# A change to a kernel

A Trainium2 kernel in Tile for eight cores. Each change is traced through the code before it is run; then its result is given, and at the end why.

## The inputs

From the reference program:

~~~python
D_MODEL = 1024
BATCH = 1
SEQ = 256
DEPTH = 2
GRID_W = 64
CTX_LEN = 256
QBLK = 128
EPS = 1e-6
NEG_INF = -1e30
ROPE_DIM = 64
ROPE_BASE = 10000.0
N_MOD = 9
FFN_DIM = 2816
FFN_RES = 0.5
N_BRANCH = 3
DIFF_D = 64
DIFF_HEADS = D_MODEL // (2 * DIFF_D)
DIFF_V = 2 * DIFF_D
WIN_HEAD_DIM = 64
WIN_Q_HEADS = D_MODEL // WIN_HEAD_DIM
WIN_KV_HEADS = WIN_Q_HEADS // 4
WIN_GROUP = WIN_Q_HEADS // WIN_KV_HEADS
WINDOW = 128
WIN_SCALE = WIN_HEAD_DIM ** -0.5
MLA_HEADS = D_MODEL // 128
MLA_Q_RANK = 384
MLA_KV_RANK = 256
MLA_NOPE = 128
MLA_ROPE = ROPE_DIM
MLA_V = 128
MLA_SCALE = (MLA_NOPE + MLA_ROPE) ** -0.5
MIX_SPLITS = (
    DIFF_HEADS * 2 * DIFF_D,
    DIFF_HEADS * 2 * DIFF_D,
    DIFF_HEADS * DIFF_V,
    WIN_Q_HEADS * WIN_HEAD_DIM,
    WIN_KV_HEADS * WIN_HEAD_DIM,
    WIN_KV_HEADS * WIN_HEAD_DIM,
    MLA_Q_RANK,
    MLA_KV_RANK,
    MLA_ROPE,
    N_BRANCH * D_MODEL,
)
MIX_IN = sum(MIX_SPLITS)
_drawn_inputs = setup_float32
def setup_float32(seed: int = 0) -> dict:
    key = jax.random.key(0)
    ks = jax.random.split(key, 19)
    nrm = lambda k, shape, scale: scale * jax.random.normal(k, shape, jnp.float32)
    return {
        'x': nrm(ks[0], (BATCH, SEQ, D_MODEL), 1.0),
        'c': nrm(ks[1], (BATCH, D_MODEL), 1.0),
        'ctx': nrm(ks[2], (BATCH, CTX_LEN, D_MODEL), 1.0),
        'c_ctx': nrm(ks[3], (D_MODEL,), 1.0),
        'ada_w': nrm(ks[4], (DEPTH, D_MODEL, N_MOD * D_MODEL), 0.3 * D_MODEL ** -0.5),
        'ada_b': nrm(ks[5], (DEPTH, N_MOD * D_MODEL), 0.02),
        'norm_g': 1.0 + nrm(ks[6], (DEPTH, 6, D_MODEL), 0.02),
        'ffn_w_in': nrm(ks[7], (DEPTH, 2, D_MODEL, 2 * FFN_DIM), D_MODEL ** -0.5),
        'ffn_w_out': nrm(ks[8], (DEPTH, 2, FFN_DIM, D_MODEL), FFN_DIM ** -0.5),
        'mix_w_in': nrm(ks[9], (DEPTH, D_MODEL, MIX_IN), D_MODEL ** -0.5),
        'diff_lambda': nrm(ks[10], (DEPTH, 4, DIFF_D), 0.1),
        'diff_subln_g': 1.0 + nrm(ks[11], (DEPTH, DIFF_V), 0.02),
        'win_sink': nrm(ks[12], (DEPTH, WIN_Q_HEADS), 0.5),
        'mla_q_norm_g': 1.0 + nrm(ks[13], (DEPTH, MLA_Q_RANK), 0.02),
        'mla_kv_norm_g': 1.0 + nrm(ks[14], (DEPTH, MLA_KV_RANK), 0.02),
        'mla_w_uq': nrm(ks[15], (DEPTH, MLA_Q_RANK, MLA_HEADS * (MLA_NOPE + MLA_ROPE)), MLA_Q_RANK ** -0.5),
        'mla_w_ukv': nrm(ks[16], (DEPTH, MLA_KV_RANK, MLA_HEADS * (MLA_NOPE + MLA_V)), MLA_KV_RANK ** -0.5),
        'branch_w': nrm(ks[17], (DEPTH, N_BRANCH, D_MODEL, D_MODEL), D_MODEL ** -0.5),
        'mix_w_out': nrm(ks[18], (DEPTH, D_MODEL, D_MODEL), D_MODEL ** -0.5),
    }
def setup_float32(seed=0):
    import zlib
    import numpy as np
    out = dict(_drawn_inputs(seed))
    spreads = {}
    factors = {'norm_g': 5.389,
     'diff_lambda': 5.383,
     'diff_subln_g': 8.0,
     'win_sink': 8.0,
     'mla_q_norm_g': 8.0,
     'mla_kv_norm_g': 8.0}
    for name, (base, spread) in spreads.items():
        noise = np.random.default_rng([zlib.crc32(name.encode()), seed]).standard_normal(out[name].shape)
        drawn = base * np.exp(spread * noise) if base else spread * noise
        out[name] = jnp.asarray(drawn.astype(out[name].dtype))
    for name, factor in factors.items():
        out[name] = (out[name] * factor).astype(out[name].dtype)
    return out
def setup_inputs():
    return {k: jnp.asarray(v).astype(jnp.bfloat16) for k, v in setup_float32(0).items()}
~~~

## The kernel

This version passes the check below. Parts that the changes do not touch are left out, as marked.

~~~python
import math
import numpy as np
import concourse.bass as bass
from concourse import mybir
BF = mybir.dt.bfloat16
F16 = mybir.dt.float16
F32 = mybir.dt.float32
AF = mybir.ActivationFunctionType
ALU = mybir.AluOpType
AX = mybir.AxisListType
ALL = ("core_a", "core_b", "hbm")
NCORE = 8
G8 = [list(range(8))]
D = 1024
KB = 8
EPS = 1e-6
FF = 352
MT = [(0, 128), (128, 128), (256, 96)]
def input_shard_spec():
    return {
        "x": (None, ALL, None),
        "ctx": (None, ALL, None),
        "mla_w_uq": (None, None, ALL),
        "mla_w_ukv": (None, None, ALL),
        "branch_w": (None, None, None, ALL),
    }
# ... lines 27 to 46 left out
SWAP = [i ^ 16 for i in range(32)]
def kernel(tc, ins, outs):
    nc = tc.nc
    from contextlib import ExitStack
    with ExitStack() as st:
        _body(tc, nc, ins, outs[0], st)
def _body(tc, nc, ins, out, st):
    V, S, GP = nc.vector, nc.scalar, nc.gpsimd
    def nosync(after, before):
        tc.add_manual_dep(
            after.ins, before.ins.name,
            mybir.DependencyInfo(mybir.DependencyClass.NoSync, mybir.DependencyReason.DATA), reason="order")
    class InOrder:
        def __init__(self, eng):
            self.eng, self.last = eng, None
        def __getattr__(self, name):
            def f(*a, **k):
                i = getattr(self.eng, name)(*a, **k)
                if self.last is not None:
                    nosync(i, self.last)
                self.last = i
                return i
            return f
    PE = InOrder(nc.tensor)
    class After:
        def __init__(self, eng, ins):
            self.eng, self.first = eng, ins
        def __getattr__(self, name):
            def f(*a, **k):
                i = getattr(self.eng, name)(*a, **k)
                nosync(i, self.first)
                return i
            return f
# ... lines 80 to 83 left out
    wp = st.enter_context(tc.sbuf_pool(name="wp", bufs=2))
    ap_ = st.enter_context(tc.sbuf_pool(name="act", bufs=1))
    tmp = st.enter_context(tc.sbuf_pool(name="tmp", bufs=2))
    pbig = st.enter_context(tc.psum_pool(name="pbig", bufs=4))
# ... lines 88 to 91 left out
    sm0 = cst.tile([16, 128], BF, name="sm0")
    sy.dma_start(out=sm0[0:8, :], in_=ins["c"].rearrange("o (k p) -> (o k) p", p=128))
    idf = cst.tile([128, 128], F32, name="idf")
    S.dma_start(out=idf[:], in_=nc.inline_tensor(ident_np, name="c_ident")[:, :])
    S.dma_start(out=sm0[8:16, :], in_=ins["c_ctx"].rearrange("(k p) -> k p", p=128))
    xin = tmp.tile([64, D], BF, name="xin", tag="rpa2", bufs=1)
# ... lines 98 to 100 left out
    sm1 = cst.tile([96, 128], BF, name="sm1")
    sm2 = cst.tile([18, 128], BF, name="sm2")
    sm3 = cst.tile([12, 128], BF, name="sm3")
# ... lines 104 to 107 left out
    def wdma(o, i):
        ins_ = sy.dma_start(out=o, in_=i)
        if gate[0] is not None:
            tc.add_manual_dep(
# ... lines 112 to 114 left out
        if len(whist) >= depth[0]:
            tc.add_manual_dep(
# ... lines 117 to 121 left out
    def wdma_k(t, src, parts=2):
        n = 8 // parts
        for h in range(parts):
            wdma(t[:, n * h : n * h + n, :], src[:, n * h : n * h + n, :])
    def load_ada(l, b0, n, t):
        src = ins["ada_w"][l].rearrange("(k p) n -> p k n", p=128)
        wdma_k(t, src[:, :, bass.ds(pid * (n * 128) + b0 * 128, n * 128)], parts=2 if n < 6 else 4 if n < 9 else 8)
    ada0 = wp.tile([128, KB * 1216], BF, name="ada0", tag="wmix")
# ... lines 130 to 132 left out
    def load_bias(l, b0, n, r0):
        sy.dma_start(
            out=sm2[r0 : r0 + n, :],
            in_=ins["ada_b"][l, bass.ds(pid * (n * 128) + b0 * 128, n * 128)].rearrange("(i p) -> i p", p=128),
        )
# ... lines 138 to 141 left out
    def load_ffn(l, f):
        n = 4 if (l, f) == (0, 0) else 2
        win = wp.tile([128, KB, 2, FF], BF, name=f"win{l}{f}", tag="win")
        src = ins["ffn_w_in"][l, f].rearrange("(k p) (h j) -> p k h j", p=128, h=2)
        for h in range(2):
            wdma_k(win[:, :, h, :], src[:, :, h, bass.ds(pid * FF, FF)], n)
        if (l, f) == (1, 1):
            return win, None
        wout = wp.tile([128, 3, D], BF, name=f"wout{l}{f}", tag="wout")
        for k, (m0, M) in enumerate(MT):
            wdma(wout[0:M, k, :], ins["ffn_w_out"][l, f, bass.ds(pid * FF + m0, M), :])
        return win, wout
    wlast = {}
    def load_last_pair(t, r):
        src = ins["ffn_w_out"][1, 1, r * FF : r * FF + 256, :]
        for k in range(2):
            wdma(t[:, k, :], src[k * 128 : k * 128 + 128, :])
        wlast[r, 0], wlast[r, 1] = t[:, 0, :], t[:, 1, :]
    def load_last_rest(t, r):
        wdma(t[0:96, :], ins["ffn_w_out"][1, 1, r * FF + 256 : r * FF + 352, :])
        wlast[r, 2] = t[0:96, :]
    def load_last_a():
        t = wp.tile([128, KB * 1216], BF, name="wlast_m", tag="wmix")[:, 0 : 9 * D].rearrange("p (k n) -> p k n", k=9)
        for r in range(4):
            load_last_pair(t[:, 2 * r : 2 * r + 2, :], r)
        load_last_rest(t[:, 8, :], 0)
    def load_last_b():
        for i in range(2):
            t = wp.tile([128, 3, D], BF, name=f"wlast_o{i}", tag="wout")
            load_last_pair(t[:, 0:2, :], 4 + i)
            load_last_rest(t[:, 2, :], 1 + i)
        t = wp.tile([128, KB, 2, FF], BF, name="wlast_i", tag="win")
        t = t[:].rearrange("p k h j -> p (k h j)")[:, 0 : 5 * D].rearrange("p (k n) -> p k n", k=5)
        load_last_pair(t[:, 0:2, :], 6)
        y = ap_.tile([128, 2, D], BF, name="wlast_y", tag="Y1", bufs=1)
# ... lines 177 to 179 left out
        y = ap_.tile([128, 2, D], BF, name="wlast_p", tag="P1", bufs=1)
# ... lines 181 to 188 left out
    cosT = cst.tile([128, 256], F32, name="cosT")
    wdma(o=cosT[:], i=nc.inline_tensor(cos_np, name="c_cos")[:, :])
    sinT = cst.tile([128, 256], F32, name="sinT")
    wdma(o=sinT[:], i=nc.inline_tensor(sin_np, name="c_sin")[:, :])
    maskT = cst.tile([128, 2, 128], F32, name="maskT")
    wdma(o=maskT[:], i=nc.inline_tensor(mask_np, name="c_mask")[:, :, :])
    oneh = cst.tile([128, 8], F32, name="oneh")
# ... lines 196 to 199 left out
    dl = cst.tile([128, 512], BF, name="dl")
    wdma(o=dl[:], i=ins["diff_lambda"].rearrange("l a d -> (l a d)").partition_broadcast(128))
    sink = cst.tile([128, 2, 2], BF, name="sink")
    for l in range(2):
        wdma(o=sink[:, l, :], i=ins["win_sink"][l, bass.ds(pid * 2, 2)].partition_broadcast(128))
    NW = 1216
    def load_mix(l):
        w = wp.tile([128, KB, NW], BF, name=f"wmix{l}", tag="wmix")
        src = ins["mix_w_in"][l].rearrange("(k p) n -> p k n", p=128)
        def ld(dst, width, base, off):
            wdma_k(w[:, :, dst : dst + width], src[:, :, bass.ds(off + base, width)])
# ... lines 211 to 220 left out
        uq = wp.tile([128, 3, 192], BF, name=f"uq{l}", tag="uq")
        wdma(uq[:], ins["mla_w_uq"][l].rearrange("(k p) n -> p k n", p=128))
        ukv = wp.tile([128, 2, 256], BF, name=f"ukv{l}", tag="ukv")
# ... lines 224 to 227 left out
    def load_mix2(l):
        bw = wp.tile([128, 3, KB, 128], BF, name=f"bw{l}", tag="bw", bufs=1)
        for b in range(3):
            wdma_k(bw[:, b, :, :], ins["branch_w"][l, b].rearrange("(k p) n -> p k n", p=128))
        wo = wp.tile([128, KB, D], BF, name=f"wo{l}", tag="wo", bufs=1)
        wdma_k(wo[:], ins["mix_w_out"][l].rearrange("(k p) n -> p k n", p=128), 4)
        return bw, wo
# ... lines 235 to 237 left out
    def batch_b():
        depth[0] = 2
        mixw2[0] = load_mix2(0)
        ffn_w[0, 1] = load_ffn(0, 1)
        adaw[1] = wp.tile([128, KB * 1216], BF, name="ada1", tag="wmix")[:, 0 : KB * 1152].rearrange(
            "p (k n) -> p k n", k=KB)
        load_ada(1, 0, 9, adaw[1])
        ffn_w[1, 0] = load_ffn(1, 0)
        depth[0] = 1
        mixw[1] = load_mix(1)
        depth[0] = 2
        mixw2[1] = load_mix2(1)
    def batch_c():
        ffn_w[1, 1] = load_ffn(1, 1)
        load_last_a()
    identh = cst.tile([128, 128], F16, name="identh")
    V.tensor_copy(identh[:], idf[:])
    identb = cst.tile([128, 128], BF, name="identb")
    V.tensor_copy(identb[:], idf[:])
    onesb = cst.tile([128, 128], BF, name="onesb")
    V.memset(onesb[:], 1.0)
    onesd = cst.tile([128, 128], BF, name="onesd")
    V.memset(onesd[:], 1.0 / D)
    onesf = cst.tile([128, 128], F32, name="onesf")
    V.memset(onesf[:], 1.0)
    p0 = ptp.tile([128, 16], BF, name="p0", tag="tp")
    PE.transpose(p0[:], sm0[:], identb[0:16, 0:16])
    cT = p0[:].rearrange("p (s k) -> p s k", s=2)
    th = tmp.tile([128, 2, KB], F32, name="th_c", tag="thc")
# ... lines 267 to 270 left out
    sc = tmp.tile([128, 2, KB], F32, name="sc", tag="scc")
    silu = cst.tile([128, 2, 2, KB], F16, name="silu")
# ... lines 273 to 276 left out
    def exchange(dst, src, stream, **kind):
        n0 = len(nc.cur_bb.bb.instructions)
        def new():
            return [
                i for i in nc.cur_bb.bb.instructions[n0:]
                if isinstance(i, mybir.InstRemoteDMABroadcastHostgenTriggerAnt)]
        with tc.collective(replica_groups=G8, shared_outs=[dst], sems=1, stream=stream) as cc:
            ready = new()
            if len(triggers) >= 2:
                for i in ready:
                    tc.add_manual_dep(
# ... lines 288 to 293 left out
    def ag(dst, src, pat="R p f -> S p R f", stream=None):
        exchange(dst, src, stream, repeat=pat)
    def a2a(dst, src, pat="R p S f -> S p R f", stream=None):
        exchange(dst, src, stream, rearrange=pat)
    mods = {}
    def ada_part(l, adat, m0, n, r0, pe_after=None, v_after=None):
        ps = ppj.tile([128, n, 4], F32, name=f"ada_ps{l}{m0}", tag="pj")
        for i in range(n):
            for k in range(KB):
# ... lines 303 to 305 left out
                )
                if pe_after is not None and i == 0 and k == 0:
                    nosync(m_, pe_after)
        own = cst.tile([128, n, 2], F32, name=f"own{l}{m0}")
        hi = tmp.tile([128, n, 2], F32, name=f"adhi{l}{m0}", tag=f"adhi{m0}")
        v_ = V.tensor_tensor(
            hi[:], ps[:, :, 0:2], s2[:, r0 : r0 + n].unsqueeze(2).to_broadcast([128, n, 2]), ALU.add)
        if v_after is not None:
            nosync(v_, v_after)
        V.tensor_tensor(own[:], ps[:, :, 2:4], hi[:], ALU.add)
        g = cst.tile([128, n * KB, 2], F32, name=f"mods{l}{m0}")
# ... lines 317 to 320 left out
    def mk_coef(l, which, parts="AG"):
        shift, scale, gate = 3 * which, 3 * which + 1, 3 * which + 2
        if "A" in parts:
            A = cst.tile([128, KB, 2], F32, name=f"A{l}{which}")
# ... lines 325 to 328 left out
        if "G" in parts:
            Gt = cst.tile([128, KB, 2], F32, name=f"G{l}{which}")
# ... lines 331 to 334 left out
    epsT = cst.tile([128, 1], F32, name="epsT")
    V.memset(epsT[:], EPS)
    def rsqrt(src, shape, name):
        v = tmp.tile(shape, F32, name=name + "v", tag=f"rv{shape[1:]}")
        S.activation(v[:], src, AF.Ln, bias=epsT[:])
        r = tmp.tile(shape, F32, name=name + "r", tag=f"rr{shape[1:]}")
        S.activation(r[:], v[:], AF.Exp, scale=-0.5)
        return r
    def bc_t(a):
        return a.unsqueeze(2).to_broadcast([128, KB, 32])
    def bc_k(a):
        return a.unsqueeze(1).to_broadcast([128, KB, 32])
    def sumsq(src, nm):
        sq = tmp.tile([128, KB, 32], BF, name=nm + "sq", tag="sq")
        S.activation(sq[:], src, AF.Square)
        return sq
    def sumsq_mm(sq, nm):
        ps = ppj.tile([128, 32], F32, name=nm + "ss", tag="pj")
        for k in range(KB):
            PE.matmul(ps[:], lhsT=onesd[:], rhs=sq[:, k, :], start=(k == 0), stop=(k == KB - 1))
        return ps
    xres = {}
    hg_op = []
    def pre_norm(s, l, which, nm):
        xr = xres[s]
        sq = sumsq(xr[:], nm + "p")
        A, Sh, _ = coef[l, which]
        xa = tmp.tile([128, KB, 32], F32, name=nm + "xa", tag="xa")
        hg_op.append(V.tensor_tensor(xa[:], xr[:], bc_t(A[:, :, s]), ALU.mult))
        yield
        ss = sumsq_mm(sq, nm + "p")
        rs = rsqrt(ss[:], [128, 32], nm + "pr")
        V.tensor_tensor(xa[:], xa[:], bc_k(rs[:]), ALU.mult)
        hg_op.append(hgather(s, xa, Sh, nm))
    def hgather(s, xa, Sh, nm):
        g = ap_.tile([128, KB, 256], F16, name=nm + "hg", tag=f"hg{s}", bufs=1)
        hm = tmp.tile([128, KB, 32], F16, name=nm + "hm", tag="hm")
        gs = g[:].rearrange("p k (r t) -> p k r t", r=8)
        n = KB if s == 1 else 4
        for h in range(0, KB, n):
            k = slice(h, h + n)
            i = V.tensor_tensor(
                hm[:, k, :], xa[:, k, :], Sh[:, k, s].unsqueeze(2).to_broadcast([128, n, 32]), ALU.add)
            ag(gs[:, k], hm[:, k, :], "R p k t -> S p k R t", stream=f"g{s}{h}")
        hg[s] = g
        return i
    def post_norm(s, l, which, P, nm):
        if which == 1:
            Y = tmp.tile([128, 8, 32], F16, name=nm + "Y", tag=f"Mg{s}", bufs=1)
            a2a(Y[:], P[:].rearrange("p (s t) -> p s t", s=8), stream=f"y{s}")
            yield
            ps = ppj.tile([128, KB, 32], F32, name=nm + "ys", tag="pj")
# ... lines 387 to 391 left out
        else:
            Y = P[1]
            yield
            ps = ppj.tile([128, KB, 32], F32, name=nm + "ys", tag="pj")
# ... lines 396 to 402 left out
        yg = tmp.tile([128, KB, 32], F32, name=nm + "yg", tag="xa")
# ... lines 404 to 408 left out
        xn = ap_.tile([128, KB, 32], F32, name=nm + "xn", tag=f"xres{s}", bufs=2)
        V.tensor_tensor(xn[:], yg[:], xres[s][:], ALU.add)
        xres[s] = xn
    def post_pre(s, l, which, P, nm, nxt):
        yield from post_norm(s, l, which, P, nm)
        if nxt is not None:
            yield from pre_norm(s, l if nxt else l + 1, nxt, nm + "n")
    def run(g):
        for _ in g:
            pass
    def step(g, n=1):
        for _ in range(n):
            next(g, None)
    def evac_partial(psy, P, j):
        o = P[:, j // 2, :, 2 * (j % 2) : 2 * (j % 2) + 2, :].rearrange("p s k t -> p k s t")
        i = psy[:].rearrange("p k (s t) -> p k s t", s=8)
        if j % 2 == 1:
            S.activation(o, i, AF.Copy)
        else:
            V.tensor_copy(o, i)
    class Ffn:
        def __init__(self, s, l, f, nm):
            self.s, self.nm = s, nm
            self.win, self.wout = ffn_w[l, f]
            self.z = tmp.tile([128, 3, 256], F16, name=nm + "z", tag=f"z{s}", bufs=1)
        def up(self, hg, mi):
            m0, M = MT[mi]
            nm = self.nm
            pa = ppj.tile([128, 256], F32, name=nm + f"a{mi}", tag="pj")
            pb = pbig.tile([128, 256], F32, name=nm + f"b{mi}", tag="big")
            for h, ps in ((0, pa), (1, pb)):
                for k in range(KB):
                    self.pe = PE.matmul(
                        ps[0:M, :], lhsT=self.win[:, k, h, m0 : m0 + M], rhs=hg[:, k, :],
                        start=(k == 0), stop=(k == KB - 1))
                if h == 0:
                    a = tmp.tile([128, 256], F32, name=nm + f"ca{mi}", tag="ffa")
                    V.tensor_scalar(a[0:M, :], pa[0:M, :], -44.0, None, ALU.max)
                    e = tmp.tile([128, 256], F32, name=nm + f"e{mi}", tag="ffe")
# ... lines 448 to 453 left out
        def down(self):
            nm = self.nm
            s = self.s
            P = ap_.tile([128, 2, 8, 4, 32], F16, name=nm + "P", tag=f"P{s}", bufs=1)
            Y = ap_.tile([128, 2, 8, 128], F16, name=nm + "Y", tag=f"Y{s}", bufs=1)
            self.P = (P, Y)
            psy = []
            def mms(j, i, kt):
                mb = 2 * j + i
                K = MT[kt][1]
                PE.matmul(
                    psy[j][:, i, :], lhsT=self.wout[0:K, kt, mb * 128 : mb * 128 + 128], rhs=self.z[0:K, kt, :],
                    start=(kt == 0), stop=(kt == 2))
            def begin(j):
                psy.append(pbig.tile([128, 2, 256], F32, name=nm + f"y{j}", tag="big"))
                mms(j, 0, 0)
                mms(j, 0, 1)
# ... lines 471 to 484 left out
    def rope(dst, src, cs, sn, P, n, nm):
        c_ = cs.unsqueeze(1).to_broadcast([P, n, 256])
        s_ = sn.unsqueeze(1).to_broadcast([P, n, 256])
        sh = tmp.tile([128, n, 256], F32, name=nm + "sh", tag=f"rsh{n}", bufs=1)
        V.stream_shuffle(sh[0:P].rearrange("p n t -> p (n t)"), src.rearrange("p n t -> p (n t)"), SWAP)
        a = tmp.tile([128, n, 256], F32, name=nm + "ra", tag=f"rpa{n}", bufs=1)
        V.tensor_tensor(a[0:P], src, c_, ALU.mult)
        V.tensor_tensor(sh[0:P], sh[0:P], s_, ALU.mult)
        V.tensor_tensor(dst, a[0:P], sh[0:P], ALU.add)
    SC = 0.125
    MSC = (192.0) ** -0.5
    def mix(l, prev):
        last = l == 1
        w, uq, ukv = mixw[l]
        nm = f"m{l}"
        qs = [0] if last else [0, 1]
        def proj_to(o, s, c0, M=128):
            for k in range(KB):
                i = PE.matmul(o, lhsT=w[:, k, c0 : c0 + M], rhs=hg[s][:, k, :], start=(k == 0), stop=(k == KB - 1))
            return i
        def proj(s, c0, tagn):
            ps = ppj.tile([128, 256], F32, name=nm + tagn, tag="pj")
            proj_to(ps[:], s, c0)
            return ps
        L = {}
        after_dve = []
        def latent(s):
            ps = ppj.tile([128, 256], F32, name=nm + f"lat{s}", tag="pj")
            first = proj_to(ps[:], s, 512)
            if s == 0:
                gate[0] = first
                (batch_c if last else batch_b)()
            LPf = tmp.tile([128, 130], F32, name=nm + f"LP{s}", tag="LP")
            LP = LPf[:].bitcast(F16)
            sq = tmp.tile([128, 256], BF, name=nm + f"lsq{s}", tag="lsq")
# ... lines 520 to 523 left out
            pss = ppj.tile([128, 2], F32, name=nm + f"lss{s}", tag="pj")
# ... lines 525 to 529 left out
            Lg = ap_.tile([128, 8, 130], F32, name=nm + f"L{s}", tag=f"L{s}", bufs=1)
            ag(Lg[:], LPf[:], stream="m")
            L[s] = (Lg[:].bitcast(F16), Lg[:, :, 128:130])
        DKQ = ap_.tile([128, 4, 256], F16, name=nm + "DKQ", tag="DKQ")
        WKQ = ap_.tile([128, 4, 256], F16, name=nm + "WKQ", tag="WKQ")
        KN = ap_.tile([128, 512], F16, name=nm + "KN", tag="KN")
        VD = ap_.tile([128, 4, 192], F16, name=nm + "VD", tag="VD")
        VM = ap_.tile([128, 4, 128], F16, name=nm + "VM", tag="VM")
        QN, QR, TG = {}, {}, {}
        def qk(s, T, cq, ck, tagn):
            pool, tag = (pbig, "big") if s == 0 else (ppj, "pj")
            ps = pool.tile([128, 2, 256], F32, name=nm + tagn + str(s), tag=tag)
            if s == 0:
# ... lines 543 to 547 left out
                if after_dve and V is nc.vector:
                    V = After(nc.vector, after_dve[0])
                rope(T[:, 0:2, :], ps[:], cosT[:], sinT[:], 128, 2, nm + tagn)
                V = V0
# ... lines 552 to 559 left out
        def vals(s, tb):
            pv = ppj.tile([128, 256], F32, name=nm + f"v{s}{tb}", tag="pj")
            for k in range(KB):
                PE.matmul(
                    pv[:, 0:192], lhsT=hg[s][:, k, tb * 128 : tb * 128 + 128], rhs=w[:, k, 1024:1216],
                    start=(k == 0), stop=(k == KB - 1))
            S.activation(VD[:, 2 * s + tb, :], pv[:, 0:192], AF.Copy)
        def gate_(s, b):
            if s not in TG:
                TG[s] = ap_.tile([128, 3, 256], F32, name=nm + f"TG{s}", tag=f"TG{s}")
            ps = proj(s, 640 + b * 128, f"g{s}{b}")
            a = TG[s][:, b, :]
            V.tensor_scalar(a, ps[:], -44.0, None, ALU.max)
            S.activation(a, a, AF.Exp, scale=-1.0)
            S.activation(a, a, AF.Ln, bias=1.0)
            S.activation(a, a, AF.Exp, scale=-1.0)
        rsq = {}
        def mla_up(s):
            Lg, stat = L[s]
            sv = tmp.tile([128, 2, 2], F32, name=nm + f"sv{s}", tag="sv")
            i = V.tensor_tensor(sv[:, 0, :], stat[:, 0, :], stat[:, 1, :], ALU.add)
            if s == 0:
                nosync(i, hg_op[-1])
            V.tensor_tensor(sv[:, 1, :], stat[:, 3, :], stat[:, 4, :], ALU.add)
            V.tensor_tensor(sv[:, 0, :], sv[:, 0, :], stat[:, 2, :], ALU.add)
            V.tensor_scalar(sv[:, 0, :], sv[:, 0, :], 256.0 / 384.0, None, ALU.mult)
            rs = tmp.tile([128, 4], F32, name=nm + f"lrs{s}", tag="lrs")
            S.activation(sv[:], sv[:], AF.Ln, bias=epsT[:], scale=1.0 / 256.0)
            S.activation(rs[:], sv[:].rearrange("p a b -> p (a b)"), AF.Exp, scale=-0.5)
            if s in qs:
                rq = tmp.tile([128, 2], F32, name=nm + f"rq{s}", tag="rq")
                V.tensor_scalar(rq[:], rs[:, 0:2], MSC, None, ALU.mult)
                rsq[s] = rq
            dg = tmp.tile([128, 2, 128], F32, name=nm + f"dg{s}", tag="dg", bufs=1)
            i = V.tensor_tensor(
                dg[:], idf[:].unsqueeze(1).to_broadcast([128, 2, 128]),
                rs[:, 2:4].unsqueeze(2).to_broadcast([128, 2, 128]), ALU.mult)
            if s == 0:
                after_dve[:] = [i]
            yield
            psb = ppj.tile([128, 256], F32, name=nm + f"psb{s}", tag="pj")
            PE.matmul(psb[:], lhsT=onesf[:], rhs=dg[:].rearrange("p a b -> p (a b)"), start=True, stop=True)
            rb = tmp.tile([128, 256], F32, name=nm + f"rb{s}", tag="rb")
            S.activation(rb[:], psb[:], AF.Copy)
            yield
            ps = ppj.tile([128, 256], F32, name=nm + f"kn{s}", tag="pj")
            for k in range(2):
                PE.matmul(ps[:], lhsT=ukv[:, k, 0:128], rhs=Lg[:, 3 + k, 0:256], start=(k == 0), stop=(k == 1))
            V.tensor_tensor(KN[:, s * 256 : s * 256 + 256], ps[:], rb[:], ALU.mult)
            if s in qs:
                yield
                ps = ppj.tile([128, 256], F32, name=nm + f"qr{s}", tag="pj")
                for k in range(3):
                    PE.matmul(ps[0:64, :], lhsT=uq[:, k, 128:192], rhs=Lg[:, k, 0:256], start=(k == 0), stop=(k == 2))
                QR[s] = ap_.tile([64, 256], F16, name=nm + f"QR{s}", tag=f"QR{s}")
                if s == 0:
                    rope(QR[s][:].unsqueeze(1), ps[0:64, :].unsqueeze(1), cosT[0:64, :], sinT[0:64, :], 64, 1, nm + "qrr")
                else:
                    S.activation(QR[s][:], ps[0:64, :], AF.Copy)
                yield
                ps = ppj.tile([128, 256], F32, name=nm + f"qn{s}", tag="pj")
                for k in range(3):
                    PE.matmul(ps[:], lhsT=uq[:, k, 0:128], rhs=Lg[:, k, 0:256], start=(k == 0), stop=(k == 2))
                QN[s] = ap_.tile([128, 256], F16, name=nm + f"QN{s}", tag=f"QN{s}")
                S.activation(QN[s][:], ps[:], AF.Copy)
            for tb in range(2):
                yield
                pv = ppj.tile([128, 256], F32, name=nm + f"vm{s}{tb}", tag="pj")
                for k in range(2):
                    PE.matmul(
                        pv[:, 0:128], lhsT=Lg[:, 3 + k, tb * 128 : tb * 128 + 128], rhs=ukv[:, k, 128:256],
                        start=(k == 0), stop=(k == 1))
                S.activation(VM[:, 2 * s + tb, :], pv[:, 0:128], AF.Copy, scale=rs[:, 2 + tb : 3 + tb])
        Yg = {}
        class Pair:
            def __init__(self, s, emits, scale, un, sink=False, light=False):
                self.light = light
                self.s, self.un, self.nk = s, un, 512 if s == 0 else 256
                nk = self.nk
                mx = tmp.tile([128, 2], F32, name=un + "mx", tag="mx", bufs=4)
                pss = []
                for c in range(2):
                    pss.append(pbig.tile([128, 512], F32, name=un + f"S{c}", tag="big"))
                rest = [emits[c](pss[c]) for c in range(2)]
                for c in range(2):
                    ps = pss[c]
                    if rest[c] is not None:
                        rest[c]()
                    i = V.reduce_max(mx[:, c : c + 1], ps[:, 0:nk], AX.X, negate=True)
                nb_ = tmp.tile([128, 2], F32, name=un + "nb", tag="nb", bufs=4)
                self.nb_, self.pss, self.sink, self.scale = nb_, pss, sink, scale
                if sink:
                    V.scalar_tensor_tensor(nb_[:], mx[:], scale, sinkn[:, l, :], ALU.mult, ALU.min)
                elif isinstance(scale, float):
                    V.tensor_scalar(nb_[:], mx[:], scale, None, ALU.mult)
                else:
                    V.tensor_tensor(nb_[:], mx[:], scale[:], ALU.mult)
            def exps(self):
                un, nk, nb_, pss, scale = self.un, self.nk, self.nb_, self.pss, self.scale
                den = tmp.tile([128, 2], F32, name=un + "den", tag="den", bufs=4)
                sc = [scale, scale] if isinstance(scale, float) else [scale[:, 0:1], scale[:, 1:2]]
                self.Pt = []
                for c in range(2):
                    Pt = tmp.tile([128, 512], F16, name=un + f"P{c}", tag="Pt", bufs=4)
                    i = S.activation(
                        Pt[:, 0:nk], pss[c][:, 0:nk], AF.Exp, bias=nb_[:, c : c + 1], scale=sc[c],
                        accum_out=den[:, c : c + 1])
                    self.Pt.append(Pt)
                self.den = den
                if self.sink:
                    self.es = tmp.tile([128, 2], F32, name=un + "es", tag="es", bufs=4)
                    V.tensor_tensor(self.es[:], nb_[:], sinkf[:, l, :], ALU.add)
                    S.activation(self.es[:], self.es[:], AF.Exp)
            def recip(self):
                if self.sink:
                    V.tensor_tensor(self.den[:], self.den[:], self.es[:], ALU.add)
                self.rc = tmp.tile([128, 2], F32, name=self.un + "rc", tag="rc", bufs=4)
                V.reciprocal(self.rc[:], self.den[:])
                return self.rc
            def turn(self):
                nb = self.nk // 128
                pT = ptp.tile([128, 2, 4, 128], F16, name=self.un + "pT", tag="tp")
                self.PT = []
                for c in range(2):
                    for b in range(nb):
                        PE.transpose(pT[:, c, b, :], self.Pt[c][:, b * 128 : b * 128 + 128], identh[:])
                for c in range(2):
                    T = tmp.tile([128, 4, 128], F16, name=self.un + f"PT{c}", tag="PT", bufs=4)
                    if c == 0 or self.light:
                        V.tensor_copy(T[:, 0:nb, :], pT[:, c, 0:nb, :])
                    else:
                        S.activation(T[:, 0:nb, :], pT[:, c, 0:nb, :], AF.Copy)
                    self.PT.append(T)
            def pv(self, c, U, Vt):
                nb = self.nk // 128
                b0 = 0 if self.s == 0 else 2
                for b in range(nb):
                    PE.matmul(U, lhsT=self.PT[c][:, b, :], rhs=Vt(b0 + b), start=(b == 0), stop=(b == nb - 1))
        def kq(s, T, r0, qb):
            q = T[r0 : r0 + 64, 0 if s == 0 else 3, qb * 128 : qb * 128 + 128]
            k = T[r0 : r0 + 64, 1:3, :] if s == 0 else T[r0 : r0 + 64, 2, :]
            return q, k.rearrange("p a t -> p (a t)") if s == 0 else k
        def gather(s, b, yh, gain=None):
            un = nm + f"y{s}{b}"
            pt = ppj.tile([128, 2, 128], F16, name=un + "yt", tag="pj")
            for qb in range(2):
                PE.transpose(pt[:, qb, :], yh[:, qb, :], identh[:])
            pay = tmp.tile([128, 256], F16, name=un + "pay", tag="pay")
            src = pt[:].rearrange("p a b -> p (a b)")
            if gain is None:
                S.activation(pay[:], src, AF.Copy)
            else:
                S.activation(pay[:], src, AF.Copy, scale=gain)
            Yt = ap_.tile([128, 8, 256], F16, name=nm + f"Yg{s}{b}", tag=["Y", "P", "hg"][b] + str(s), bufs=1)
            ag(Yt[:], pay[:], stream=f"h{s}{b}")
            Yg[s, b] = Yt
        class Diff:
            b = 0
            def __init__(self, s):
                self.s = s
                self.p = {}
                self.nq = 2
            def scores(self, qb):
                def emit(c):
                    def f(ps):
                        q, k = kq(self.s, DKQ, 64 * c, qb)
                        PE.matmul(ps[:, 0 : 512 if self.s == 0 else 256], lhsT=q, rhs=k, start=True, stop=True)
                    return f
                if qb == 0:
                    s = self.s
                    self.yu = tmp.tile([128, 2, 128], F32, name=nm + f"yu{s}", tag="yu")
                    self.ssq = tmp.tile([128, 2], F32, name=nm + f"ssq{s}", tag="ssq")
                self.p[qb] = Pair(self.s, [emit(0), emit(1)], SC, nm + f"d{self.s}{qb}")
            def turn(self, qb):
                self.p[qb].turn()
            def values(self, qb):
                if qb == 0:
                    self.U = pu.tile([128, 2, 2, 128], F32, name=nm + f"dU{self.s}", tag="u")
                U, yu, rc = self.U, self.yu, self.p[qb].recip()
                V.tensor_tensor(rc[:, 1:2], rc[:, 1:2], nlam[:, l : l + 1], ALU.mult)
                for c in range(2):
                    self.p[qb].pv(c, U[:, qb, c, :], lambda b: VD[:, b, 0:128])
                V.tensor_scalar(yu[:, qb, :], U[:, qb, 0, :], rc[:, 0:1], None, ALU.mult)
                V.scalar_tensor_tensor(yu[:, qb, :], U[:, qb, 1, :], rc[:, 1:2], yu[:, qb, :], ALU.mult, ALU.add)
                jk = tmp.tile([128, 128], BF, name=nm + f"jk{self.s}{qb}", tag="jk")
                S.activation(jk[:], yu[:, qb, :], AF.Square, accum_out=self.ssq[:, qb : qb + 1])
                if qb == 1:
                    s = self.s
                    rs = tmp.tile([128, 2], F32, name=nm + f"drs{s}", tag="drs")
                    S.activation(rs[:], self.ssq[:], AF.Ln, bias=epsT[:], scale=1.0 / 128)
                    S.activation(rs[:], rs[:], AF.Exp, scale=-0.5)
                    self.yh = tmp.tile([128, 2, 128], F16, name=nm + f"yh{s}", tag="yh", bufs=3)
                    V.tensor_tensor(self.yh[:], yu[:], rs[:].unsqueeze(2).to_broadcast([128, 2, 128]), ALU.mult)
            def done(self):
                gather(self.s, 0, self.yh, sg[:, l : l + 1])
        class Win(Diff):
            b = 1
            def scores(self, qb):
                def emit(c):
                    def f(ps):
                        s = self.s
                        q, k = kq(s, WKQ, 64 * c, qb)
                        PE.matmul(ps[:, 0 : 512 if s == 0 else 256], lhsT=q, rhs=k, start=True, stop=(s == 1))
                        if s == 0:
                            o = 128 - qb * 128
                            return lambda: PE.matmul(
                                ps[:, o : o + 128], lhsT=identb[:], rhs=maskb[:, qb, :], start=False, stop=True)
                    return f
                self.p[qb] = Pair(self.s, [emit(0), emit(1)], SC, nm + f"w{self.s}{qb}", sink=True, light=True)
            def values(self, qb):
                s = self.s
                if qb == 0:
                    self.U = pu.tile([128, 2, 2, 64], F32, name=nm + f"wU{s}", tag="u")
                    self.yh = tmp.tile([128, 2, 2, 64], F16, name=nm + f"wyh{s}", tag="yh", bufs=3)
                self.p[qb].recip()
                for c in range(2):
                    self.p[qb].pv(c, self.U[:, qb, c, :], lambda b: VD[:, b, 128:192])
                V.tensor_tensor(
                    self.yh[:, qb], self.U[:, qb], self.p[qb].rc[:].unsqueeze(2).to_broadcast([128, 2, 64]), ALU.mult)
            def done(self):
                gather(self.s, 1, self.yh[:].rearrange("p a h d -> p a (h d)"))
        class Mla(Diff):
            b = 2
            def __init__(self, s):
                super().__init__(s)
                self.nq = 1
            def scores(self, _):
                s = self.s
                def emit(qb):
                    def f(ps):
                        q0 = qb * 128
                        if s == 0:
                            PE.matmul(ps[:, 0:512], lhsT=QN[s][:, q0 : q0 + 128], rhs=KN[:, 0:512], start=True, stop=False)
                            for s2_ in range(2):
                                PE.matmul(
                                    ps[:, s2_ * 256 : s2_ * 256 + 256], lhsT=QR[s][:, q0 : q0 + 128],
                                    rhs=L[s2_][0][0:64, 5, 0:256], start=False, stop=(s2_ == 1))
                        else:
                            PE.matmul(ps[:, 0:256], lhsT=QN[s][:, q0 : q0 + 128], rhs=KN[:, 256:512], start=True, stop=False)
                            PE.matmul(
                                ps[:, 0:256], lhsT=QR[s][:, q0 : q0 + 128], rhs=L[1][0][0:64, 5, 0:256],
                                start=False, stop=True)
                    return f
                self.p[0] = Pair(s, [emit(0), emit(1)], rsq[s], nm + f"c{s}", light=True)
            def values(self, _):
                s = self.s
                U = pu.tile([128, 2, 128], F32, name=nm + f"cU{s}", tag="u")
                self.yh = tmp.tile([128, 2, 128], F16, name=nm + f"cyh{s}", tag="yh", bufs=3)
                rc = self.p[0].recip()
                for qb in range(2):
                    self.p[0].pv(qb, U[:, qb, :], lambda b: VM[:, b, :])
                V.tensor_tensor(self.yh[:], U[:], rc[:].unsqueeze(2).to_broadcast([128, 2, 128]), ALU.mult)
            def done(self):
                gather(self.s, 2, self.yh)
        mg = {}
        def branch(s, b):
            bw, _ = mixw2[l]
            if b == 0:
                mg[s] = tmp.tile([128, 256], F32, name=nm + f"mg{s}", tag="mg")
            ps = ppj.tile([128, 256], F32, name=nm + f"br{s}{b}", tag="pj")
            for k in range(KB):
                PE.matmul(ps[:], lhsT=bw[:, b, k, :], rhs=Yg[s, b][:, k, :], start=(k == 0), stop=(k == KB - 1))
            if b == 0:
                V.tensor_tensor(mg[s][:], TG[s][:, b, :], ps[:], ALU.mult)
            else:
                t = tmp.tile([128, 256], F32, name=nm + f"mt{s}{b}", tag="mt")
                V.tensor_tensor(t[:], TG[s][:, b, :], ps[:], ALU.mult)
                o = mg[s]
                if b == 2:
                    o = tmp.tile([128, 256], F16, name=nm + f"mh{s}", tag="mh")
                V.tensor_tensor(o[:], mg[s][:], t[:], ALU.add)
                mg[s] = o if b == 2 else mg[s]
        up = {s: mla_up(s) for s in range(2)}
        lat = {s: latent(s) for s in range(2)}
        qkg = {("k", s): qk(s, DKQ, 0, 128, "dk") for s in range(2)}
        qkg.update({("w", s): qk(s, WKQ, 256, 384, "wk") for s in range(2)})
        unit = {}
        for s in qs:
            unit["D", s], unit["W", s], unit["M", s] = Diff(s), Win(s), Mla(s)
        post = {}
        def do(tok):
            c, a = tok[0], [int(x) for x in tok[1:] if x.isdigit()]
            if c == "P":
                step(prev)
                after_dve[:] = [hg_op[-1]]
            elif c == "l":
                step(lat[a[0]])
            elif c == "k":
                step(qkg["k", a[0]])
            elif c == "w":
                step(qkg["w", a[0]])
            elif c == "v":
                vals(a[0], a[1])
            elif c == "g":
                gate_(a[0], a[1])
            elif c == "u":
                step(up[a[0]])
            elif c == "b":
                branch(a[0], a[1])
            elif c == "x":
                if a[0] not in post:
                    post[a[0]] = post_pre(a[0], l, 1, mg[a[0]], f"l{l}pm{a[0]}", 2)
                step(post[a[0]])
            elif c == "H":
                warm(int(tok[1:]))
            elif c == "h":
                warm(int(tok[1:]), ppj, "pj")
            elif c == "L":
                load_last_b()
            elif c == "a":
                ada_part(1, adaw[1], 0, 9, 9)
            else:
                u = unit[tok[1], a[0]]
                if c == "E":
                    u.done()
                else:
                    {"A": u.scores, "X": lambda q: u.p[q].exps(), "B": u.turn, "C": u.values}[c](*a[1:])
        for tok in START.split():
            do(tok)
        nonlocal V, S
        V, S = InOrder(nc.vector), InOrder(nc.scalar)
        V.last = hg_op[-1]
        for tok in (ORDER1 if last else ORDER0).split():
            do(tok)
        if last:
            run(post[0])
        V, S = nc.vector, nc.scalar
        if last:
            return None
        for q in range(3):
            mk_coef(1, q)
        return post[1]
    START = """
        l0 k0 P l0 v00 P k0 v01 w0 P
    """
    ORDER0 = """
        u0 g01 w0 H8 u0 H4 k1 g10 AD01 l1 u0 l1 XD01 AD00 v10 XD00 u0 BD01 u1 w1 u0 BD00 AW00 AW01 u1 v11 u1 XW00 u1
        CD00 u1 CD01 u1 BW00 XW01 g12 AM00 u1 BW01 u0 CW00 XM00 u0 AD10 CW01 XD10 ED0 AD11 BM00 XD11 g00 AW10
        BD10 EW0 CM00 XW10 AW11 EM0 BD11 CD10 g02 CD11 b00 AM10 BW10 XW11 b01 XM10 b02 BW11 x0 g11 CW10 CW11
        BM10 ED1 EW1 CM10 x0 EM1 x0 b10 b11 x0 b12 x1 a
    """
    ORDER1 = """
        u0 g01 g02 H8 u0 H4 k1 w0 u0 AD00 u0 l1 XD00 l1 AD01 L w1 XD01 BD00 AW00 v10 v11 u1 XW00 u0 AW01 u1
        BD01 CD00 u1 u0 CD01 u1 u0 XW01 BW00 AM00 ED0 BW01 h6 CW00 h2 CW01 XM00 BM00 h2 EW0 u1 CM00 h4 EM0 g00
        b00 b01 h5 b02 x0
    """
    def ffn_stage(l, f, which, nxt, nm, prev=None):
        F = {s: Ffn(s, l, f, nm + str(s)) for s in range(2)}
        for mi in range(3):
            u = F[0].up(hg[0], mi)
            step(u)
            if prev is not None and mi > 0:
                step(prev)
            run(u)
            if prev is not None and mi == 0:
                step(prev)
        d = F[0].down()
        step(d)
        if prev is not None:
            run(prev)
        first = (l, f) == (0, 0)
        u = F[1].up(hg[1], 0)
        if first:
            step(u)
        run(d)
        p0 = post_pre(0, l, which, F[0].P, nm + "p0", nxt)
        step(p0)
        run(u)
        if first:
            run(F[1].up(hg[1], 1))
            ada_part(0, ada0b, 2, 7, 2)
            mk_coef(0, 0, "G")
            step(p0)
        else:
            step(p0)
            u = F[1].up(hg[1], 1)
            step(u)
            step(p0)
            step(u)
        u = F[1].up(hg[1], 2)
        step(u)
        if first:
            mk_coef(0, 1)
            mk_coef(0, 2)
        step(p0)
        step(u)
        d = F[1].down()
        step(d)
        run(p0)
        if first:
            late_consts(hg_op[-1])
        run(d)
        p1 = post_pre(1, l, which, F[1].P, nm + "p1", nxt)
        step(p1)
        return p1
    def warm(n, pool=pu, tag="u"):
        ps = pool.tile([128, 256], F32, name=f"warm{n}", tag=tag)
        for i in range(n):
            PE.matmul(ps[:, 0:256], lhsT=identh[:], rhs=warmh[:], start=True, stop=True)
    warmh = cst.tile([128, 256], F16, name="warmh")
    GP.memset(warmh[:], 0.0)
    hg = {}
    xhat = {}
    def start_x():
        for h in range(2):
            pt = pbig.tile([128, 4, 64], BF, name=f"xt{h}", tag="big")
            for k in range(4):
                kk = h * 4 + k
                PE.transpose(pt[:, k, :], xin[:, kk * 128 : kk * 128 + 128], identb[0:64, 0:64])
            for s in range(2):
                V.tensor_copy(xres[s][:, 4 * h : 4 * h + 4, :], pt[:, :, 32 * s : 32 * s + 32])
    for s in range(2):
        xres[s] = ap_.tile([128, KB, 32], F32, name=f"xr0{s}", tag=f"xres{s}", bufs=2)
    start_x()
    p2 = pbig.tile([128, 18], BF, name="p2", tag="big")
    PE.transpose(p2[:], sm2[:], identb[0:18, 0:18])
    s2 = cst.tile([128, 18], F32, name="s2")
    V.tensor_copy(s2[:], p2[:])
    ada_part(0, ada0a, 0, 2, 0)
    p1 = pbig.tile([128, 96], BF, name="p1", tag="big")
    PE.transpose(p1[:], sm1[:], identb[0:96, 0:96])
    nT = cst.tile([128, 2, 6, KB], F32, name="nT")
    V.tensor_copy(nT[:].rearrange("p l s k -> p (l s k)"), p1[:])
    iss = {s: sumsq_mm(sumsq(xres[s][:], f"i{s}"), f"i{s}") for s in range(2)}
    def start_hat(s):
        rs = rsqrt(iss[s][:], [128, 32], f"i{s}")
        xhat[s] = tmp.tile([128, KB, 32], F32, name=f"xhat{s}", tag="xa")
        return V.tensor_tensor(xhat[s][:], xres[s][:], bc_k(rs[:]), ALU.mult)
    start_hat(0)
    mk_coef(0, 0, "A")
    started = None
    for s in range(2):
        if s == 1:
            nosync(start_hat(1), started)
        A, Sh, _ = coef[0, 0]
        V.tensor_tensor(xhat[s][:], xhat[s][:], bc_t(A[:, :, s]), ALU.mult)
        started = hgather(s, xhat[s], Sh, f"i{s}")
    warm(19)
    cosL = sinL = gown = nlam = sinkf = sinkn = sg = maskb = None
    def late_consts(after):
        nonlocal V, cosL, sinL, gown, nlam, sinkf, sinkn, sg, maskb
        V = After(nc.vector, after)
        p3 = pbig.tile([128, 12], BF, name="p3", tag="big")
        PE.transpose(p3[:], sm3[:], identb[0:12, 0:12])
        s3 = cst.tile([128, 12], F32, name="s3")
        V.tensor_copy(s3[:], p3[:])
        maskb = cst.tile([128, 2, 128], BF, name="maskb")
        V.tensor_copy(maskb[:], maskT[:])
        prod = tmp.tile([128, 2, 2, 64], F32, name="prod", tag="rpa1", bufs=1)
        dl5 = dl[:].rearrange("p (l a b d) -> p l a b d", l=2, a=2, b=2)
        V.tensor_tensor(prod[:], dl5[:, :, :, 0, :], dl5[:, :, :, 1, :], ALU.mult)
        lsum = cst.tile([128, 2, 2], F32, name="lsum")
        V.tensor_reduce(lsum[:], prod[:], AX.X, ALU.add)
        lexp = cst.tile([128, 2, 2], F32, name="lexp")
        S.activation(lexp[:], lsum[:], AF.Exp)
        nlam = cst.tile([128, 2], F32, name="nlam")
        linit = [0.8 - 0.6 * math.exp(-0.3 * l) for l in range(2)]
        V.tensor_tensor(nlam[:], lexp[:, :, 1], lexp[:, :, 0], ALU.subtract)
        for l in range(2):
            V.tensor_scalar(nlam[:, l : l + 1], nlam[:, l : l + 1], -linit[l], None, ALU.add)
        sinkf = cst.tile([128, 2, 2], F32, name="sinkf")
        V.tensor_copy(sinkf[:], sink[:])
        sinkn = cst.tile([128, 2, 2], F32, name="sinkn")
        V.tensor_scalar(sinkn[:], sink[:], -1.0, None, ALU.mult)
        gl = cst.tile([128, 2, 8], F32, name="gl")
        V.memset(gl[:], 1.0)
        V.tensor_copy(gl[:, :, 0:3], s3[:, 2:8].rearrange("p (l k) -> p l k", l=2))
        V.tensor_copy(gl[:, :, 3:5], s3[:, 8:12].rearrange("p (l k) -> p l k", l=2))
        V.tensor_tensor(gl[:], gl[:], oneh[:].unsqueeze(1).to_broadcast([128, 2, 8]), ALU.mult)
        gown = cst.tile([128, 2], F32, name="gown")
        V.tensor_reduce(gown[:], gl[:], AX.X, ALU.add)
        sg = cst.tile([128, 2], F32, name="sg")
        for l in range(2):
            V.tensor_scalar(sg[:, l : l + 1], s3[:, l : l + 1], 1.0 - linit[l], None, ALU.mult)
        cosL = cst.tile([128, 2, 256], F32, name="cosL")
        V.tensor_scalar(cosL[:, 0, :], cosT[:], -1.0, oneh[:, 5:6], ALU.add, ALU.mult)
        for l in range(2):
            V.tensor_scalar(cosL[:, 1 - l, :], cosL[:, 0, :], 1.0, gown[:, 1 - l : 2 - l], ALU.add, ALU.mult)
        sinL = cst.tile([128, 256], F32, name="sinL")
        V.tensor_scalar(sinL[:], sinT[:], oneh[:, 5:6], None, ALU.mult)
        V = nc.vector
    b = ffn_stage(0, 0, 0, 1, "l0a")
    b = mix(0, b)
# ... lines 1043 to 1046 left out
    F = Ffn(0, 1, 1, "l1b0")
    Zg = []
    for mi, (m0, M) in enumerate(MT):
        run(F.up(hg[0], mi))
        z = tmp.tile([128, 8, 32], F16, name=f"Zg{mi}", tag=["Mg0", "Mg1", "Zg"][mi], bufs=1)
        a2a(z[0:M], F.z[0:M, mi, :].rearrange("p (s t) -> p s t", s=8), stream=f"z{mi}")
        Zg.append(z)
    def hj(a):
        return a.rearrange("p (j h) t -> p h j t", h=2)
    def turn(src, name):
        pt = pbig.tile([128, 2, 128], F32, name=name, tag="big")
        for h in range(2):
            PE.transpose(pt[:, h, :], src[:, h].rearrange("p j t -> p (j t)"), idf[:])
        return pt
    xp = tmp.tile([128, 2, 4, 32], F32, name="xp", tag="xa")
    V.tensor_copy(xp[:], hj(xres[0][:]))
    xTd = ap_.tile([128, 352], F32, name="xTd", tag="P0", bufs=1)
# ... lines 1064 to 1068 left out
    ps = ppj.tile([128, KB, 32], F32, name="lastY", tag="pj")
# ... lines 1070 to 1076 left out
    Gt = coef[1, 2][2]
    sq = sumsq(ps[:], "last")
    yg = tmp.tile([128, 2, 4, 32], F32, name="lastyg", tag="xa")
    V.tensor_tensor(yg[:], hj(ps[:]), hj(bc_t(Gt[:, :, 0])), ALU.mult)
    ss = sumsq_mm(sq, "last")
    rs = xTd[:, 320:321]
    V.tensor_tensor_reduce(jd, ss[:], diag, 1.0, 0.0, ALU.mult, ALU.add, rs)
    S.activation(rs, rs, AF.Ln, bias=epsT[:])
    S.activation(rs, rs, AF.Exp, scale=-0.5)
    xt = tmp.tile([128, 2, 128], BF, name="xt", tag="rsh2", bufs=1)
    Xw = wp.tile([128, KB * 1216], BF, name="Xg", tag="wmix")
# ... lines 1088 to 1098 left out
~~~

## The check

Each version is built for the chip and then run in the instruction-level simulator with its race detector on. The run must end, and the outputs must be finite and agree with the reference within bounds. A version can fail by a data race, a semaphore race, a deadlock, NaN or inf, wrong values, a read of memory that it has not written, or a refusal by the build. The simulator fills memory that was never written with NaN and refuses most reads of bytes that still belong to an earlier tile. Tile gives a tile its slot at its first write; tiles of one tag take their slots in the order in which the code first writes them, while other ready work may be reordered; a deadlock over slots is found when the kernel is built. The race detector takes semaphore waits and drains, with what follows from them, as order. Queue order serves between TensorE's matmuls and transposes, except in the row-tile case below; on another engine it does not order a compute instruction's write after an earlier compute instruction's read, whatever the distance. It also counts as data races, when nothing orders them, two engines on one PSUM bank and 32-partition quadrant, reads included; two matmuls from different row tiles of one tiling mode into one bank and quadrant; and two Pool instructions in which different Q7 cores both read or both write the same 16 partitions, the cores being counted from each operand's start partition. A wait on an engine's compute instruction covers its earlier compute instructions. Most reads of SBUF or PSUM bytes last written under another tensor's name are refused, padding included.

## Change 1, to the kernel above

~~~diff
--- before.py
+++ after.py
@@ -710,7 +710,7 @@
                 S.activation(pay[:], src, AF.Copy)
             else:
                 S.activation(pay[:], src, AF.Copy, scale=gain)
-            Yt = ap_.tile([128, 8, 256], F16, name=nm + f"Yg{s}{b}", tag=["Y", "P", "hg"][b] + str(s), bufs=1)
+            Yt = ap_.tile([128, 8, 256], F16, name=nm + f"Yg{s}{b}", tag=["Y", "P", "hg"][b] + str(s) if b < 2 or not last else "hg1", bufs=1)
             ag(Yt[:], pay[:], stream=f"h{s}{b}")
             Yg[s, b] = Yt
         class Diff:
@@ -901,7 +901,7 @@
     ORDER1 = """
         u0 g01 g02 H8 u0 H4 k1 w0 u0 AD00 u0 l1 XD00 l1 AD01 L w1 XD01 BD00 AW00 v10 v11 u1 XW00 u0 AW01 u1
         BD01 CD00 u1 u0 CD01 u1 u0 XW01 BW00 AM00 ED0 BW01 h6 CW00 h2 CW01 XM00 BM00 h2 EW0 u1 CM00 h4 EM0 g00
-        b00 b01 h5 b02 x0
+        b00 b01 b02 x0
     """
     def ffn_stage(l, f, which, nxt, nm, prev=None):
         F = {s: Ffn(s, l, f, nm + str(s)) for s in range(2)}
~~~

### Trace

1. Hunk 1, in `gather`: the tag of `Yt`, a [128, 8, 256] F16 tile, becomes `"hg1"` when `last` is true and b = 2. Otherwise it stays `["Y", "P", "hg"][b] + str(s)`. The pool `ap_`, bufs=1, the shape, the stream `h{s}{b}` and `Yg[s, b]` are unaltered. Hunk 2, `ORDER1`: `h5` between b01 and b02 goes, that is one `warm(5, ppj, "pj")`: one PSUM tile of tag `pj` and five matmuls.

2. Which calls see the new tag? The conditional covers the whole concatenation: b = 0 gives Y, b = 1 gives P, and mix(0) has `last` false, so it keeps hg0 and hg1. In mix(1), `qs = [0]`, so the one changed call is EM0 with s = 0, b = 2: hg0 becomes hg1. `last` is a local of `mix` set before `gather` is defined, so the name resolves.

3. Size of slot hg1: the tile of `hgather` is [128, KB, 256] F16 with KB = 8, 4096 bytes per partition, the same as `Yt`. No space grows.

4. Is a reader of the old hg1 tile issued after EM0? Readers of `hg[1]` go through `proj_to`, `vals` and `qk`. START touches s = 1 only through P, which produces the tile. ORDER1 has k1, l1, l1, w1, v10, v11, all before EM0; there is no g1x token in it. After the mix, the printed last stage uses `run(F.up(hg[0], mi))` only. So the slot's release waits on PE work already issued ahead of EM0's transposes, and no cycle can form there.

5. The old hg0 tile: `g00` comes after EM0 and reads `hg[0]`. Before the change the gather into hg0 had to wait for g00's matmuls; that wait goes. It guarded only hg0's bytes, and `Yt` no longer lies there. The next hg0 tile comes from `pre_norm(0, 1, 2, ...)` inside `run(post[0])`, after x0; it waits for g00, the last reader in code order. The path b02, `mg`, `a2a`, `post_norm`, `hgather` is later in any case.

6. Does another tile claim hg1 meanwhile? `load_last_b` prints the tags wout, win, Y1 and P1; part of it is left out. Its printed room is 3 remaining slices of `wlast_i`, 2 of `wlast_y` and 2 of `wlast_p`, seven in all; what remains is pair 7 (2) and rests 3 to 7 (5), also seven. The printed tiles thus have room without hg1; the omitted assignment stays unseen.

7. The write is remote: peers write this core's hg1. `ag` names `shared_outs=[dst]`, and `exchange` collects ready instructions; part of it is left out. The destination tile is declared to the collective as before, so a core's ready follows its own hg1 release. Every core runs the same program, so the slot matches.

8. Could the earlier ready of stream `h02` meet a peer's wait from the mix(0) round? The old hg0 release implied that all peers had passed b02 of layer 0, since hg0's contents come from the s = 0 path. The s = 1 path alone does not imply that. But `PE = InOrder(nc.tensor)` places v11 after START's l0, v00 and v01, which read the layer-1 `hg[0]`; these waited for all peers' s = 0 gathers, which stand downstream of b02. A wait on v11's PE work covers those earlier matmuls, so the old implication survives.

9. Reader of the new bytes: `branch(0, 2)` reads `Yg[0, 2][:, k, :]` for k = 0..7. The gather fills S = 0..7, all 256 columns, under the same tile name. b02 comes after EM0 in code, so Tile gives it the read-after-write wait.

10. Removing h5: `warm` has no consumer and no evacuation. PE's neighbours become b01's last matmul and b02's first. With one fewer `pj` tile, b02's `ps` takes the slot after b01's; each earlier `pj` tile has a V or S reader that does not depend on b02. The lost block carried no wait for data, only a slot release. b02 opens with `start=(k == 0)`, so leftover written-bits do not matter.

11. Order on V and S: EM0's `pay` copy on S precedes g00's exps as before. The gather does not hold either engine, so their in-order chains close no loop.

12. Weighing: no fault found. The riskiest new access is the peers' write into hg1; it is closed by v11 being the last printed reader, ahead of EM0, and by PE order behind START's hg0 reads. What remains is the left-out part of `exchange` and of `load_last_b`. The forecast is a pass.

Verdict before the run: it passes the check (chance of passing: 88 in 100).

### Result

The version passed the check.

## Why change 1 passed

A near version deadlocked:

~~~text
concourse.bass_interp.DeadlockException: Deadlock detected!
Tile m1Yg02_3463 (needed by I-3464, InstRemoteDMABroadcastHostgenTriggerAnt from kernel.py::283) is waiting for a slot of tag 'P1' of pool 'act' (bufs=1); all of that tag's slots are held by wlast_p_3146.
If the tiles on a line above must be live at the same time, raise bufs= for their tag or give some of them another tag.
Core 0, ins I-3466, InstRemoteDMABroadcastHostgenTriggerAnt from kernel.py::291 deadlocked waiting for instruction I-3464, InstRemoteDMABroadcastHostgenTriggerAnt from kernel.py::283 to complete in instruction I-3466
[cut]
~~~

From that version to this one:

~~~diff
--- before.py
+++ after.py
@@ -711,5 +711,5 @@
             else:
                 S.activation(pay[:], src, AF.Copy, scale=gain)
-            Yt = ap_.tile([128, 8, 256], F16, name=nm + f"Yg{s}{b}", tag=["Y", "P", "hg"][b] + str(s) if b < 2 or not last else "P1", bufs=1)
+            Yt = ap_.tile([128, 8, 256], F16, name=nm + f"Yg{s}{b}", tag=["Y", "P", "hg"][b] + str(s) if b < 2 or not last else "hg1", bufs=1)
             ag(Yt[:], pay[:], stream=f"h{s}{b}")
             Yg[s, b] = Yt
~~~

Nothing breaks because tag `hg1` is free of later readers when `EM0` gathers. In `mix(1)`, `qs = [0]`, so `EM0` is the only call that the conditional moves. The old `hg1` tile is the layer's `hg[1]`. Its printed uses in `ORDER1` are `k1`, the first `l1` (the one `proj_to` in `latent`), `w1`, `v10` and `v11`, all ahead of `EM0`. No `g1x` token follows, and the printed last stage reads `hg[0]`. With `bufs=1` the release waits only for work that does not depend on the gather, and `b02` reads the new tile afterwards.

The near version chose `"P1"` in the same line. `L`, ahead of `EM0`, runs `load_last_b`, whose `wlast_p` takes that one slot for weights of the last stage. The message says so: `m1Yg02_3463` waits for `P1`, held by `wlast_p_3146`, and I-3466 waits on I-3464. The likely reader that would free it is a final-stage matmul, in left-out lines; that stage needs `b02`, which needs this gather.

The rule, from the message and Tile's slots: a one-slot tag must not be held by a tile whose last reader depends on the new tile. The kernel before the change used `hg0`, freed by `g00`. Dropping `h5` removed only matmuls that nobody reads.

On a chip. No chip run of this version is shown, and a pass in the simulator leaves that open.

The trace in hindsight. The forecast was right. Step 4 decided it: every printed reader of the old `hg1` stands before `EM0`. Step 6 rightly kept `P1` on the list of slots that `load_last_b` takes.

Step 8 is false in "The s = 1 path alone does not imply that": in `ORDER0` `b12` follows `b02` on the in-order PE, and `x1` sends what `b12` made.

Step 9 is false in "The gather fills S = 0..7": in the pattern `R p f -> S p R f` the tile's axis of eight, which k indexes, is R, the sender; S counts the receivers. The conclusion that all eight blocks are filled stands.

Step 10 is false in "each earlier `pj` tile has a V or S reader": the tiles of `h6`, `h2`, `h2` and `h4` have none.

Steps 6, 7 and 11 leaned on left-out parts of `load_last_b` and `exchange`; the pass settles both doubts for the simulator only.

To carry over. When a collective's destination moves to another one-slot tag, list every tile that holds that tag at that point and check that its last reader does not depend on the new tile. Prefetched weights can hold the tag until the end of the kernel.
